# A change to a kernel

A Trainium2 kernel in raw Bass. Each change is traced through the code before it is run; then its result is given, and at the end why.

## The inputs

From the reference program:

~~~python
D_MODEL = 1024
BATCH = 1
SEQ = 1024
DEPTH = 2
N_MIXERS = 2
N_ATTN_LAYERS = (DEPTH + 1) // 2
N_POOL_LAYERS = DEPTH // 2
N_HEADS = 8
HEAD_DIM = D_MODEL // (2 * N_HEADS)
V_DIM = 2 * HEAD_DIM
QK_WIDTH = 2 * N_HEADS * HEAD_DIM
ROT_DIM = HEAD_DIM // 4
ROPE_THETA = 500000.0
Q_BLOCK = 128
SUBLN_EPS = 1e-5
POOL_WINDOWS = (2, 4, 8, 16)
N_POOL_GROUPS = len(POOL_WINDOWS)
POOL_GROUP_DIM = D_MODEL // N_POOL_GROUPS
N_GROUPS = 4
EXPERTS_PER_GROUP = 8
N_EXPERTS = N_GROUPS * EXPERTS_PER_GROUP
TOP_K = 2
D_EXPERT = D_MODEL // 2
MOE_BLOCK = 128
ROUTER_BIAS_SCALE = 0.01
DEEPNORM_ALPHA = (2 * DEPTH) ** 0.25
DEEPNORM_BETA = (8 * DEPTH) ** -0.25
LN_EPS = 1e-5
CHUNK = 64
EPS = 1e-6
ROPE_THETA_2 = 10000.0
RET_HEADS = 4
RET_HEAD_DIM = 64
RET_WIDTH = RET_HEADS * RET_HEAD_DIM
MLA_HEADS = 8
MLA_NOPE = 64
MLA_ROPE = 32
MLA_V = 64
MLA_WIDTH = MLA_HEADS * MLA_V
MLA_Q_RANK = 256
MLA_KV_RANK = 128
GLA_HEADS = 4
GLA_DK = 32
GLA_DV = 64
GLA_KWIDTH = GLA_HEADS * GLA_DK
def setup_inputs(seed=0):
    out = dict(first_inputs(seed))
    for name, value in second_inputs(seed + 1).items():
        if name != "x":
            out[name + "_2"] = value
    return out
def setup_inputs(seed=0):
    import zlib
    import numpy as np
    out = dict(_drawn_inputs(seed))
    spreads = {}
    factors = {'attn_lk1': 3.566,
     'attn_lq2': 4.2,
     'attn_sub_g': 4.379,
     'pool_scale': 6.112,
     'moe_b_grp_router': 6.973,
     'moe_b_exp_router': 5.045,
     'norm_w_2': 6.9,
     'ada_b_2': 2.87,
     'mla_q_norm_2': 8.0,
     'w_uq_2': 2.723,
     'mla_kv_norm_2': 8.0,
     'gla_b_g2_2': 8.0,
     'gla_norm_2': 8.0,
     'final_norm_2': 2.874}
    for name, (base, spread) in spreads.items():
        noise = np.random.default_rng([zlib.crc32(name.encode()), seed]).standard_normal(out[name].shape)
        drawn = base * np.exp(spread * noise) if base else spread * noise
        out[name] = jnp.asarray(drawn.astype(out[name].dtype))
    for name, factor in factors.items():
        out[name] = (out[name] * factor).astype(out[name].dtype)
    return out
~~~

## The kernel

This version passes the check below. Parts that the changes do not touch are left out, as marked.

~~~python
import math
from contextlib import ExitStack
import numpy as np
import concourse.bass as bass
from concourse import mybir
F32 = mybir.dt.float32
I32 = mybir.dt.int32
ALU = mybir.AluOpType
ACT = mybir.ActivationFunctionType
AX = mybir.AxisListType
P = 128
SEQ = 1024
D = 1024
TILES = SEQ // P
KC = D // P
HALF = 512
# ... lines 17 to 24 left out
RMS_EPS = 1e-6
# ... lines 26 to 34 left out
RH, RD = 4, 64
# ... lines 36 to 40 left out
COLS = {}
# ... lines 42 to 46 left out
IN_COLS = _at
NCHUNK = 6
CW = IN_COLS // NCHUNK
# ... lines 50 to 83 left out
class Phase:
# ... lines 85 to 94 left out
    def sem(self, name):
        s = self.nc.alloc_semaphore(f"{self.name}_{name}")
        self.sems.append(s)
        return s
# ... lines 99 to 103 left out
class Chain:
    def __init__(self, eng, sem, base=0):
        self.eng, self.sem, self.base, self.n = eng, sem, base, 0
    def __call__(self, ins):
        self.n += 1
        ins.then_inc(self.sem, 1)
        return ins
    def wait(self):
# ... lines 112 to 117 stand in the diff
def phase_qkv(nc, K, x, w_qkv, qkv, y=None):
    with Phase(nc, "qkv") as ph:
        w = ph.sb("w", [P, KC, QKV])
        xin = ph.sb("x", [P, D])
        xT = ph.sb("xT", [P, KC, P])
        row = ph.sb("row", [P, QKV])
# ... lines 124 to 130 stand in the diff
        with nc.Block() as block:
# ... lines 132 to 139 stand in the diff
                        sp.dma_start(y[b * P:(b + 1) * P, :], zero[:, :]).then_inc(zeroed, 16)
                def store(i):
                    sp.wait_ge(rot_done, i + 1)
                    sp.dma_start(rows(qkv, i), row[:, :]).then_inc(stored, 16)
                with sp.Fori(0, TILES - 1) as i:
                    sp.wait_ge(tp_ready, 2 * i + 2)
                    sp.dma_start(xin[:, :], rows(x, i + 1)).then_inc(x_in, 16)
                    store(i)
                store(TILES - 1)
                sp.wait_ge(stored, 16 * (TILES + 1))
# ... lines 150 to 155 left out
            def _(pe):
                with pe.Fori(0, TILES) as i:
                    pe.wait_ge(x_in, 16 * i + 16)
                    for b in range(2):
                        for k in range(4):
# ... lines 161 to 169 stand in the diff
                                                    start=(k == 0), stop=(k == KC - 1))
                        last.then_inc(acc_ready, 1)
            @block.scalar
            def _(act):
                for _ in range(NCHUNK):
                    act.sem_inc(row_ready, 1)
                act.sem_inc(stored, 16)
                with act.Fori(0, TILES) as i:
                    for b in range(2):
                        act.wait_ge(tp_ready, 2 * i + b + 1)
                        act.copy(xT[:, 4 * b:4 * b + 4, :], tp[:, b, :, :]).then_inc(xT_ready, 1)
                    for c in range(NCHUNK):
                        act.wait_ge(acc_ready, NCHUNK * i + c + 1)
                        if c == 0:
                            act.wait_ge(stored, 16 * i + 16)
# ... lines 185 to 204 left out
def phase_attention(nc, K, name, q, k, v, out, maps, dk, dv, mask, scale, lam_parts=None, sub_g=None):
# ... lines 206 to 210 left out
    with Phase(nc, name) as ph:
# ... lines 212 to 220 left out
        qk_in, v_in, tp_ready, tp_copied, s_ready, exp_done, bias_ready, a_ready, o_ready, o_done, stored, own = (
# ... lines 222 to 224 left out
        if diff:
# ... lines 226 to 232 left out
            l_in, l_sum, l_exp, ms_ready, rstd_ready, normed = (
                ph.sem(n) for n in ("l_in", "l_sum", "l_exp", "ms_ready", "rstd_ready", "normed"))
            out_ready = normed
        with nc.Block() as block:
# ... lines 237 to 339 left out
            def _(dve):
                dve.sem_inc(o_done, 1)
                dve.sem_inc(o_done, 1)
                first = 0
                if diff:
# ... lines 345 to 356 left out
                    first = ch.n
# ... lines 358 to 423 left out
def with_constants(nc, stack, consts, body):
    parts = constant_parts()
    width = sum(a.shape[1] for a in parts.values())
    held = stack.enter_context(nc.sbuf_tensor("constants", [P, width], F32))
# ... lines 428 to 441 left out
    def heads(base, width, ap=None):
# ... lines 443 to 445 left out
def layer_norm_steps(dve, ch, r, stats, mv, ms_ready):
# ... lines 447 to 452 left out
    dve.tensor_scalar(mv[:, 1:2], mv[:, 1:2], LN_EPS, None, ALU.add).then_inc(ms_ready, 1)
def phase_out_norm(nc, K, name, mix, w_out, h_in, g, b, w_gr, b_gr, w_er, b_er, h_out, logits):
    NL = GROUPS + EXPERTS
    with Phase(nc, name) as ph:
        w = ph.sb("w", [P, KC, D])
        wr = ph.sb("wr", [P, KC, NL])
        br = ph.sb("br", [P, NL])
        gb = ph.sb("gb", [P, 2, D])
        xin, res, r, hn = (ph.sb(n, [P, D]) for n in ("x", "res", "r", "hn"))
        xT, hT = ph.sb("xT", [P, KC, P]), ph.sb("hT", [P, KC, P])
        stats, mv = ph.sb("stats", [P, 2, 6]), ph.sb("mv", [P, 2])
        rstd, half = ph.sb("rstd", [P, 1]), ph.sb("half", [P, 1])
# ... lines 465 to 480 stand in the diff
                sp.dma_start(wr[:, :, 0:GROUPS], w_gr.rearrange("(k p) n -> p k n", p=P)).then_inc(small_in, 16)
                sp.dma_start(wr[:, :, GROUPS:NL], w_er.rearrange("(k p) n -> p k n", p=P)).then_inc(small_in, 16)
                sp.dma_start(br[:, 0:GROUPS], b_gr.partition_broadcast(P)).then_inc(small_in, 16)
                sp.dma_start(br[:, GROUPS:NL], b_er.partition_broadcast(P)).then_inc(small_in, 16)
                def turn(i, transposed):
                    sp.wait_ge(tp_ready, transposed)
                    sp.dma_start(xin[:, :], rows(mix, i + 1)).then_inc(x_in, 16)
                    sp.wait_ge(r_ready, 2 * i + 4)
                    sp.dma_start(res[:, :], rows(h_in, i + 1)).then_inc(res_in, 16)
                    sp.wait_ge(h_ready, i + 1)
                    sp.dma_start(rows(h_out, i), hn[:, :]).then_inc(stored, 16)
                turn(0, 2)
                with sp.Fori(1, TILES - 1) as i:
                    turn(i, 4 * i)
                sp.wait_ge(h_ready, TILES)
                sp.dma_start(rows(h_out, TILES - 1), hn[:, :]).then_inc(stored, 16)
                sp.wait_ge(stored, 16 * (TILES + 1))
            @block.tensor
            def _(pe):
                def transposes(src, n):
                    for bnk in range(2):
                        pe.wait_ge(tp_copied, 2 * n + bnk + 1)
                        for k in range(4):
                            last = nc.tensor.transpose(tp[:, bnk, k, :], src[:, (4 * bnk + k) * P:(4 * bnk + k + 1) * P], K["ident"])
                        last.then_inc(tp_ready, 1)
# ... lines 506 to 514 stand in the diff
                                                    start=(k == 0), stop=(k == KC - 1))
                        last.then_inc(acc_ready, 1)
                def route(i, n):
                    pe.wait_ge(h_ready, i + 1)
                    transposes(hn, n)
                    pe.wait_ge(small_in, 16 * 6)
                    pe.wait_ge(tp_copied, 2 * n + 4)
# ... lines 522 to 525 left out
                project(0, 0)
                with pe.Fori(1, TILES) as i:
# ... lines 528 to 581 left out
def phase_route(nc, K, name, logits, gates, dest_i, tok_i, blk_i, pairs_i):
    T = TILES
    NL = GROUPS + EXPERTS
    with Phase(nc, name) as ph:
# ... lines 586 to 591 left out
        em, em2, M1, M2, M, S, R, Q, q1, Dst, tmp = (t3(n) for n in (
# ... lines 593 to 619 left out
                nc.tensor.matmul(pr[:, :, :], K["before"], M[:, :, :], start=True, stop=False)
# ... lines 621 to 732 left out
def phase_experts(nc, K, name, h, w_gate, w_up, w_down, tok_i, blk_i, pairs_i, y):
    FC = DE // P
    with Phase(nc, name) as ph:
# ... lines 736 to 749 left out
        x_in, idx_ready, tp_ready, xT_ready, g_ready, gu_ready, silu_done, h_ready, hp_ready, hT_ready = (
            ph.sem(n) for n in ("x_in", "idx_ready", "tp_ready", "xT_ready", "g_ready", "gu_ready", "silu_done",
                                "h_ready", "hp_ready", "hT_ready"))
        y_ready, y_done = ph.sem("y_ready"), ph.sem("y_done")
        stored = [ph.sem(f"stored{u}") for u in range(2)]
# ... lines 755 to 789 left out
                def transposes(b, u):
                    pe.wait_ge(x_in, 16 * b + 16)
                    for bnk in range(2):
                        for k in range(4):
                            last = nc.tensor.transpose(tp[:, bnk, k, :], xg[:, u, (4 * bnk + k) * P:(4 * bnk + k + 1) * P], K["ident"])
                        last.then_inc(tp_ready, 1)
# ... lines 796 to 863 left out
def phase_combine(nc, K, name, h, y, gates, dest_i, g, b, out):
    with Phase(nc, name) as ph:
# ... lines 866 to 873 left out
        small_in, h_in, y_in, idx_ready, used, ms_ready, rstd_ready, h_scaled, h_ready, stored, own, gown = (
            ph.sem(n) for n in ("small_in", "h_in", "y_in", "idx_ready", "used", "ms_ready", "rstd_ready",
                                "h_scaled", "h_ready", "stored", "own", "gown"))
# ... lines 877 to 936 left out
def phase_pool(nc, K, h, w_in, w_grp, ls, mix):
# ... lines 938 to 940 left out
    with Phase(nc, "pool") as ph:
# ... lines 942 to 953 left out
        w_in_s, small_in, x_in, tp_ready, tp_copied, u_ready, u_copied, p_ready, y_ready, y_done, stored, own, padded = (
            ph.sem(n) for n in ("w_in", "small_in", "x_in", "tp_ready", "tp_copied", "u_ready", "u_copied", "p_ready",
                                "y_ready", "y_done", "stored", "own", "padded"))
        with nc.Block() as block:
# ... lines 958 to 973 left out
            def _(pe):
# ... lines 975 to 991 left out
                def outputs(g):
                    pe.wait_ge(p_ready, CG * (g + 1))
                    for t in range(TILES):
                        if t % 2 == 0:
                            pe.wait_ge(y_done, TILES // 2 * g + t // 2 + 1)
                        for k in range(CG):
                            last = nc.tensor.matmul(yp[:, t // 2 % 2, t % 2 * PG:(t % 2 + 1) * PG], pT[:, k, t * P:(t + 1) * P],
                                                    wg[:, g, k, :], start=(k == 0), stop=(k == CG - 1))
                        if t % 2:
                            last.then_inc(y_ready, 1)
# ... lines 1002 to 1025 left out
            def _(dve):
# ... lines 1027 to 1032 left out
                def window(ct):
                    g = ct // CG
                    dve.wait_ge(u_copied, 2 * ct + 4)
                    src, step, n = u[:, :], 1, 0
                    while step < POOL_WINDOWS[g]:
                        ch(dve.tensor_tensor(s[:, n % 2, PADW:], src[:, PADW:], src[:, PADW - step:PADW + SEQ - step], ALU.add))
                        ch.wait()
                        src, step, n = s[:, n % 2, :], 2 * step, n + 1
# ... lines 1041 to 1046 left out
                def outputs(g):
                    if g > 0:
                        dve.wait_ge(stored, 16 * g)
                    for t in range(0, TILES, 2):
                        dve.wait_ge(y_ready, TILES // 2 * g + t // 2 + 1)
                        dve.tensor_tensor(ysb[:, t:t + 2, :], yp[:, t // 2 % 2, :].rearrange("p (a c) -> p a c", a=2),
                                          lsb[:, g * PG:(g + 1) * PG].unsqueeze(1).to_broadcast([P, 2, PG]), ALU.mult).then_inc(y_done, 1)
# ... lines 1054 to 1061 left out
def phase_modulation(nc, K, name, c, ada_w, ada_b, norm_w, mod):
    with Phase(nc, name) as ph:
# ... lines 1064 to 1068 left out
        acc = ph.ps("acc", [P, NCHUNK, HALF])
        w_in, c_in, b_in, c_ready, c_act, acc_ready, own = (ph.sem(n) for n in (
# ... lines 1071 to 1111 left out
def phase_angles(nc, K, positions, tabs):
# ... lines 1113 to 1117 left out
    with Phase(nc, "angles") as ph:
# ... lines 1119 to 1122 left out
        p_in, own, r_ready, t_ready = (ph.sem(n) for n in ("p_in", "own", "r_ready", "t_ready"))
# ... lines 1124 to 1157 left out
def phase_project(nc, K, name, x, w_in, q_norm, w_uq, kv_norm, w_ukv, mod, tabs, proj, mq, mk, mkv):
    AB = 3
    with Phase(nc, name) as ph:
        w = ph.sb("w", [P, KC, IN_COLS])
        wq, wkv = ph.sb("wq", [P, 2, MH * MQ]), ph.sb("wkv", [P, D])
        ln = ph.sb("ln", [P, MQR + MKVR])
        xin, h = ph.sb("x", [P, D]), ph.sb("h", [P, D])
# ... lines 1165 to 1173 left out
        tp = ph.ps("tp", [P, 2, 4, P])
# ... lines 1175 to 1184 stand in the diff
        with nc.Block() as block:
# ... lines 1186 to 1193 stand in the diff
                sp.dma_start(wkv[:, :], w_ukv).then_inc(small_in, 16)
                def load(i):
                    sp.wait_ge(h_ready, i)
                    sp.dma_start(xin[:, :], rows(x, i)).then_inc(x_in, 16)
                def store_row(i):
                    sp.wait_ge(row_done, i + 1)
                    sp.dma_start(rows(proj, i), row[:, :]).then_inc(row_stored, 16)
                def store_mla(i):
                    sp.wait_ge(mla_done, i + 1)
                    for dst, src in ((mq, q_sb), (mk, k_sb), (mkv, kv_sb)):
                        sp.dma_start(rows(dst, i), src[:, :, :].rearrange("p h c -> p (h c)")).then_inc(mla_stored, 16)
                load(1)
                store_row(0)
                with sp.Fori(1, TILES - 1) as i:
                    load(i + 1)
                    store_row(i)
                    store_mla(i - 1)
                store_row(TILES - 1)
                store_mla(TILES - 2)
                store_mla(TILES - 1)
                sp.wait_ge(row_stored, 16 * (TILES + 1))
                sp.wait_ge(mla_stored, 48 * (TILES + 1))
            @block.gpsimd
            def _(pool):
                pool.memset(half[:, :], -0.5).then_inc(h_step, 1)
                pool.wait_ge(h_step, 1)
                def modulate(i):
                    ch = Chain(pool, h_step, 4 * i + 1)
                    pool.wait_ge(x_sq, i + 1)
                    settle(pool)
                    ch(pool.tensor_scalar(ss[:, 1:2], ss[:, 0:1], 1.0 / D, RMS_EPS, ALU.mult, ALU.add))
                    ch.wait()
                    ch(pool.tensor_tensor(rstd[:, :], ss[:, 1:2], half[:, 0:1], ALU.pow))
                    ch.wait()
                    if not (isinstance(i, int) and i == 0):
                        pool.wait_ge(tp_ready, 2 * i)
                    settle(pool)
                    ch(pool.tensor_scalar(h[:, :], xin[:, :], rstd[:, 0:1], None, ALU.mult))
                    ch.wait()
                    ch(pool.tensor_tensor(h[:, :], h[:, :], mod[:, 0, :], ALU.mult))
                    ch.wait()
                    pool.tensor_tensor(h[:, :], h[:, :], mod[:, 1, :], ALU.add).then_inc(h_ready, 1)
                def latent_power(i):
                    pool.wait_ge(ms_ready, i + 1)
# ... lines 1238 to 1268 stand in the diff
                        pe.wait_ge(lp_copied, 4 * i + c + 1)
                        if c < 2:
                            n = MH * MQ // 2
                            for k in range(2):
                                last = nc.tensor.matmul(lp[:, c % 2, 0:n], latT[:, k, :], wq[:, k, c * n:(c + 1) * n],
                                                        start=(k == 0), stop=(k == 1))
                        else:
# ... lines 1276 to 1285 stand in the diff
                act.sem_inc(tp_copied, 2)
                act.sem_inc(row_copied, AB)
                act.sem_inc(lp_copied, 2)
                act.sem_inc(row_stored, 16)
                act.sem_inc(mla_stored, 48)
                def square(i):
# ... lines 1292 to 1308 stand in the diff
                        dst = q_sb if c < 2 else kv_sb
# ... lines 1310 to 1321 stand in the diff
                def rotate(ch, r1, r2, o1, o2, cos, sin, t):
# ... lines 1323 to 1331 left out
                def angles(i, heads, step):
                    a = slice(i, i + 1) if isinstance(i, int) else bass.ds(i, 1)
# ... lines 1334 to 1390 left out
def phase_mix_out(nc, K, name, proj, mla_o, x, w_g2, b_g2, gla_norm, w_out, mod, final_norm, out):
    final = final_norm is not None
    with Phase(nc, name) as ph:
# ... lines 1394 to 1419 left out
        mT = ph.sb("mT", [P, KC, P])
        xr, xn = ph.sb("xr", [P, D]), ph.sb("xn", [P, D])
        if final:
            fn, junk = ph.sb("fn", [P, D]), ph.sb("junk", [P, D])
            fs, fr = ph.sb("fs", [P, 2]), ph.sb("fr", [P, 1])
        tA, tB, sc, pf = (ph.ps(n, [P, 4, P]) for n in ("tA", "tB", "sc", "pf"))
        u0, u1, op, acc = (ph.ps(n, [P, HALF]) for n in ("u0", "u1", "op", "acc"))
        S = {n: ph.sem(n) for n in (
            "w_in", "small_in", "row_in", "v_in", "x_in", "t_ready", "t_copied", "z_ready", "z_done", "mt_ready", "mt_copied",
            "acc_ready", "x_part", "kwt_ready", "kw_ready", "rs_ready", "gs_ready", "ar_ready", "ag_ready", "u_ready",
            "s_ready", "o_ready", "rk_ready", "ab_ready", "sg_ready", "cum_ready", "exps_ready", "q_ready", "silu_done",
            "zg_ready", "ms_ready", "rms_ready", "mix_ready", "o_copied", "xn_ready", "fs_ready", "fr_ready", "stored",
            "own", "res_own", "act_own", "pool_own", "kwt_done")}
        col = {n: row[:, a:b] for n, (a, b) in COLS.items()}
        scale_g = GDK ** -0.5
        with nc.Block() as block:
            @block.sync
            def _(sp):
# ... lines 1438 to 1447 left out
                def turn(i):
                    sp.wait_ge(S["zg_ready"], i + 1)
                    sp.wait_ge(S["rs_ready"], i + 1)
                    load_row(i + 1)
                    sp.wait_ge(S["mix_ready"], i + 1)
                    load_values(i + 1)
                load_row(0)
                load_values(0)
                sp.dma_start(g2[:, :], w_g2).then_inc(S["small_in"], 16)
                with nc.allow_non_contiguous_dma(reason="one bias per partition"):
                    sp.dma_start(bg[:, :], b_g2.rearrange("o (p a) -> p (o a)", a=1)).then_inc(S["small_in"], 16)
                sp.dma_start(gn[:, :], gla_norm.partition_broadcast(P)).then_inc(S["small_in"], 16)
                if final:
                    sp.dma_start(fn[:, :], final_norm.partition_broadcast(P)).then_inc(S["small_in"], 16)
                for k in range(KC):
                    sp.dma_start(w[:, k, :], w_out[k * P:(k + 1) * P, :]).then_inc(S["w_in"], 16)
# ... lines 1464 to 1472 stand in the diff
                sp.wait_ge(S["stored"], 16 * (TILES + 1))
            @block.gpsimd
            def _(pool):
# ... lines 1476 to 1480 left out
                pool.wait_ge(S["small_in"], 64 if final else 48)
                def final_power(i):
                    pool.wait_ge(S["fs_ready"], i + 1)
                    pool.tensor_tensor(fr[:, :], fs[:, 1:2], half[:, 0:1], ALU.pow).then_inc(S["fr_ready"], 1)
                def tile(i):
                    pool.wait_ge(S["row_in"], 16 * i + 16)
                    pool.tensor_tensor(rkw[:, :].rearrange("p (h c) -> p h c", h=RH), col["rk"].rearrange("p (h c) -> p h c", h=RH),
                                       K["rkw"].unsqueeze(2).to_broadcast([P, RH, RD]), ALU.mult).then_inc(S["rk_ready"], 1)
# ... lines 1489 to 1499 stand in the diff
                with pool.Fori(1, TILES) as i:
                    tile(i)
                if final:
                    final_power(TILES - 1)
            @block.tensor
            def _(pe):
                T, M = nc.tensor.transpose, nc.tensor.matmul
                def open_tile(i):
# ... lines 1508 to 1514 left out
                    pe.wait_ge(S["small_in"], 64 if final else 48)
                    pe.wait_ge(S["t_copied"], 3 * i + 3)
                    M(tB[:, 3, :], g2[:, :], ggT[:, :], start=True, stop=True).then_inc(S["z_ready"], 1)
                    for h in range(RH):
                        for c in range(2):
                            t = slice(c * CH, (c + 1) * CH)
# ... lines 1521 to 1527 stand in the diff
                            last = T(bank[:, k, :], mixed[:, (4 * b + k) * P:(4 * b + k + 1) * P], K["ident"])
# ... lines 1529 to 1540 stand in the diff
                        for h in range(GH):
                            for c in range(2):
                                t = slice(c * CH, (c + 1) * CH)
                                last = M(pf[t, 2 * n + h // 2, h % 2 * CH:(h % 2 + 1) * CH], k_[:, h, t], q_[:, t], start=True, stop=True)
                    last.then_inc(S["gs_ready"], 1)
                    pe.wait_ge(S["v_in"], 48 * i + 48)
                    pe.wait_ge(S["rk_ready"], 2 * i + 2)
                    pe.wait_ge(S["kw_ready"], i + 1)
                    for c in range(2):
                        t = slice(c * CH, (c + 1) * CH)
                        for p in range(2):
                            M((u0, u1)[c][:, p * P:(p + 1) * P], rkw[t, p * P:(p + 1) * P], vv[t, 0, p * P:(p + 1) * P],
# ... lines 1553 to 1558 stand in the diff
                    for c in range(2):
                        t = slice(c * CH, (c + 1) * CH)
                        for p in range(2):
                            M(op[t, p * P:(p + 1) * P], rqw[:, p, t], s_r[:, c, p, :], start=True, stop=False)
                            for h in (2 * p, 2 * p + 1):
                                M(op[t, h * RD:(h + 1) * RD], a_r[t, h, :], vv[t, 0, h * RD:(h + 1) * RD], start=False, stop=(h % 2 == 1))
                        M(op[t, 256:512], qpos[:, t], s_g[:, c, :], start=True, stop=False)
                        for h in range(GH):
                            last = M(op[t, 256 + h * GDV:256 + (h + 1) * GDV], a_g[t, h, :], vv[t, 1, h * GDV:(h + 1) * GDV],
# ... lines 1568 to 1580 stand in the diff
                    act.wait_ge(S["t_ready"], 2 * i + 1)
                    act.copy(rT[:, :, :], tA[:, 0:2, :])
                    for h in range(2):
                        r = slice(RD * h, RD * h + RD)
# ... lines 1585 to 1589 left out
                def mixed_copies(i):
                    for b, bank in enumerate((tA, tB)):
                        act.wait_ge(S["mt_ready"], 2 * i + b + 1)
                        act.copy(mT[:, 4 * b:4 * b + 4, :], bank[:, :, :]).then_inc(S["mt_copied"], 1)
# ... lines 1594 to 1606 left out
                def silus(i):
                    for n, (c, a) in enumerate((("rz", 0), ("mz", 256), ("gz", 768))):
                        width = COLS[c][1] - COLS[c][0]
                        act.activation(zs[:, a:a + width], col[c], ACT.Silu).then_inc(S["silu_done"], 1)
                act.sem_inc(S["stored"], 16)
# ... lines 1612 to 1615 left out
                with act.Fori(1, TILES) as i:
# ... lines 1617 to 1623 left out
            def _(dve):
# ... lines 1625 to 1652 stand in the diff
                    ch(dve.tensor_scalar(z[:, :], tB[:, 3, :], bg[:, 0:1], None, ALU.add))
                    ch.wait()
                    dve.sem_inc(S["z_done"], 1)
# ... lines 1656 to 1675 left out
                    ch(dve.tensor_tensor(kposm[:, :, :], kpos[:, :].unsqueeze(1).to_broadcast([P, GH, P]), hm, ALU.mult))
# ... lines 1677 to 1683 stand in the diff
                    ch(dve.tensor_copy(a_g[:, :, :], pf[:, 2:4, :].rearrange("p a (b c) -> p (a b) c", c=CH)))
# ... lines 1685 to 1695 left out
                    for c in range(2):
                        for p in range(2):
                            ch(dve.scalar_tensor_tensor(s_r[:, c + 1, p, :], s_r[:, c, p, :], K["ra"][:, p:p + 1], um_r[:, c, p, :], ALU.mult, ALU.add))
# ... lines 1699 to 1704 stand in the diff
                    ch(dve.tensor_tensor(osq[:, :, :], o[:, :, :], o[:, :, :], ALU.mult))
                    ch.wait()
                    ch(dve.reduce_sum(ms[:, :], osq[:, :, :], axis=AX.X))
                    ch.wait()
                    dve.tensor_scalar(ms[:, :], ms[:, :], 1.0 / 64, RMS_EPS, ALU.mult, ALU.add).then_inc(S["ms_ready"], 1)
# ... lines 1710 to 1715 left out
                    ch(dve.tensor_tensor(mixed[:, 0:256], o2[:, 0:256], zs[:, 0:256], ALU.mult))
# ... lines 1717 to 1722 stand in the diff
                ch.wait()
                dve.wait_ge(S["small_in"], 64 if final else 48)
                dve.wait_ge(S["pool_own"], 4)
# ... lines 1726 to 1732 stand in the diff
    qkv, mix, y = scratch("qkv", SEQ, QKV), scratch("mix", SEQ, D), scratch("y", BLOCKS * P, D)
    h = [scratch(f"h{n}", SEQ, D) for n in range(4)]
    proj, mla_o, x1 = scratch("proj", SEQ, IN_COLS), scratch("mla_o", SEQ, MH * MV), scratch("x1", SEQ, D)
    mq, mk, mkv = scratch("mq", SEQ, MH * MQ), scratch("mk", SEQ, MH * MQ), scratch("mkv", SEQ, MH * (NOPE + MV))
    with ExitStack() as stack:
# ... lines 1738 to 1742 left out
        mod, tabs = held("mod", [P, 3, D]), held("tabs", [P, 2, TILES, RD // 2])
        def moe_layer(K, l, mix_w, h_in, h_mid, h_out):
            r = slice(l, l + 1)
# ... lines 1746 to 1752 left out
        def body(K):
# ... lines 1754 to 1760 left out
            src = h[3]
            for l in range(2):
# ... lines 1763 to 1770 left out
                src = x1
# ... lines 1772 to 1793 left out
~~~

## The check

Each version is built for the chip and then run in the instruction-level simulator with its race detector on. The run must end, and the outputs must be finite and agree with the reference within bounds. A version can fail by a data race, a semaphore race, a deadlock, NaN or inf, wrong values, a read of memory that it has not written, or a refusal by the build. The simulator fills memory that was never written with NaN and refuses most reads of bytes that still belong to an earlier tile.

## Change 1, to the kernel above

~~~diff
--- before.py
+++ after.py
@@ -112,6 +112,9 @@
         self.eng.wait_ge(self.sem, self.base + self.n)
 def rows(ap, i):
     return ap[i * P:(i + 1) * P, :] if isinstance(i, int) else ap[bass.ds(i * P, P), :]
+def load_columns(eng, w, src, c, width, ready):
+    s = slice(c * width, (c + 1) * width)
+    eng.dma_start(w[:, :, s], src[:, s].rearrange("(k p) n -> p k n", p=P)).then_inc(ready, 16)
 SETTLED = []
 def settle(eng):
     eng.sem_inc(SETTLED[-1], 1)
@@ -124,7 +127,8 @@
         t1 = ph.sb("t1", [P, 4, 32, ROT // 2])
         tp = ph.ps("tp", [P, 2, 4, P])
         acc = ph.ps("acc", [P, NCHUNK, HALF])
-        w_in, x_in, tp_ready, xT_ready = (ph.sem(n) for n in ("w_in", "x_in", "tp_ready", "xT_ready"))
+        w_in = [ph.sem(f"w_in{c}") for c in range(NCHUNK)]
+        x_in, tp_ready, xT_ready = (ph.sem(n) for n in ("x_in", "tp_ready", "xT_ready"))
         acc_ready, row_ready, stored, rope = (ph.sem(n) for n in ("acc_ready", "row_ready", "stored", "rope"))
         rot_done, zero_set, zeroed = ph.sem("rot_done"), ph.sem("zero_set"), ph.sem("zeroed")
         zero = ph.sb("zero", [P, D])
@@ -132,8 +136,8 @@
             @block.sync
             def _(sp):
                 sp.dma_start(xin[:, :], x[0:P, :]).then_inc(x_in, 16)
-                for k in range(KC):
-                    sp.dma_start(w[:, k, :], w_qkv[k * P:(k + 1) * P, :]).then_inc(w_in, 16)
+                for c in range(NCHUNK):
+                    load_columns(sp, w, w_qkv, c, HALF, w_in[c])
                 sp.wait_ge(zero_set, 1)
                 if y is not None:
                     for b in range(EXPERTS, BLOCKS):
@@ -161,9 +165,9 @@
                             last = nc.tensor.transpose(tp[:, b, k, :], xin[:, (4 * b + k) * P:(4 * b + k + 1) * P],
                                                        K["ident"])
                         last.then_inc(tp_ready, 1)
-                    pe.wait_ge(w_in, 16 * KC)
                     pe.wait_ge(xT_ready, 2 * i + 2)
                     for c in range(NCHUNK):
+                        pe.wait_ge(w_in[c], 16)
                         pe.wait_ge(row_ready, NCHUNK * i + c + 1)
                         for k in range(KC):
                             last = nc.tensor.matmul(acc[:, c, :], xT[:, k, :], w[:, k, c * HALF:(c + 1) * HALF],
@@ -465,16 +469,17 @@
         tp = ph.ps("tp", [P, 2, 4, P])
         acc = ph.ps("acc", [P, 2, HALF])
         lg = ph.ps("lg", [P, 1, HALF])
-        w_in, small_in, x_in, res_in, tp_ready, tp_copied, acc_ready, r_ready = (ph.sem(n) for n in (
-            "w_in", "small_in", "x_in", "res_in", "tp_ready", "tp_copied", "acc_ready", "r_ready"))
+        w_in = [ph.sem(f"w_in{c}") for c in range(2)]
+        small_in, x_in, res_in, tp_ready, tp_copied, acc_ready, r_ready = (ph.sem(n) for n in (
+            "small_in", "x_in", "res_in", "tp_ready", "tp_copied", "acc_ready", "r_ready"))
         ms_ready, rstd_ready, h_scaled, h_ready, lg_ready, lg_done, stored, own, gown = (ph.sem(n) for n in (
             "ms_ready", "rstd_ready", "h_scaled", "h_ready", "lg_ready", "lg_done", "stored", "own", "gown"))
         with nc.Block() as block:
             @block.sync
             def _(sp):
                 sp.dma_start(xin[:, :], mix[0:P, :]).then_inc(x_in, 16)
-                for k in range(KC):
-                    sp.dma_start(w[:, k, :], w_out[k * P:(k + 1) * P, :]).then_inc(w_in, 16)
+                for c in range(2):
+                    load_columns(sp, w, w_out, c, HALF, w_in[c])
                 sp.dma_start(res[:, :], h_in[0:P, :]).then_inc(res_in, 16)
                 for n, row in enumerate((g, b)):
                     sp.dma_start(gb[:, n, :], row.partition_broadcast(P)).then_inc(small_in, 16)
@@ -506,9 +511,9 @@
                 def project(i, n):
                     pe.wait_ge(x_in, 16 * i + 16)
                     transposes(xin, n)
-                    pe.wait_ge(w_in, 16 * KC)
                     pe.wait_ge(tp_copied, 2 * n + 4)
                     for c in range(2):
+                        pe.wait_ge(w_in[c], 16)
                         pe.wait_ge(r_ready, 2 * i + c + 1)
                         for k in range(KC):
                             last = nc.tensor.matmul(acc[:, c, :], xT[:, k, :], w[:, k, c * HALF:(c + 1) * HALF],
@@ -1175,10 +1180,11 @@
         acc = ph.ps("acc", [P, AB, HALF])
         lt = ph.ps("lt", [P, 4, P])
         lp = ph.ps("lp", [P, 2, HALF])
-        names = ("w_in", "small_in", "x_in", "x_sq", "h_step", "h_ready", "tp_ready", "tp_copied", "acc_ready", "row_copied",
+        w_ready = [ph.sem(f"w_in{c}") for c in range(NCHUNK)]
+        names = ("small_in", "x_in", "x_sq", "h_step", "h_ready", "tp_ready", "tp_copied", "acc_ready", "row_copied",
                  "ms_ready", "lr_ready", "lat_ready", "lt_ready", "latT_ready", "lp_ready", "lp_copied", "row_done",
                  "row_stored", "mla_done", "mla_stored", "own")
-        (w_ready, small_in, x_in, x_sq, h_step, h_ready, tp_ready, tp_copied, acc_ready, row_copied, ms_ready, lr_ready,
+        (small_in, x_in, x_sq, h_step, h_ready, tp_ready, tp_copied, acc_ready, row_copied, ms_ready, lr_ready,
          lat_ready, lt_ready, latT_ready, lp_ready, lp_copied, row_done, row_stored, mla_done, mla_stored, own) = (
             ph.sem(n) for n in names)
         col = {n: row[:, a:b] for n, (a, b) in COLS.items()}
@@ -1186,8 +1192,8 @@
             @block.sync
             def _(sp):
                 sp.dma_start(xin[:, :], x[0:P, :]).then_inc(x_in, 16)
-                for k in range(KC):
-                    sp.dma_start(w[:, k, :], w_in[k * P:(k + 1) * P, :]).then_inc(w_ready, 16)
+                for c in range(NCHUNK):
+                    load_columns(sp, w, w_in, c, CW, w_ready[c])
                 sp.dma_start(ln[:, 0:MQR], q_norm.partition_broadcast(P)).then_inc(small_in, 16)
                 sp.dma_start(ln[:, MQR:], kv_norm.partition_broadcast(P)).then_inc(small_in, 16)
                 sp.dma_start(wq[:, :, :], w_uq.rearrange("(k p) n -> p k n", p=P)).then_inc(small_in, 16)
@@ -1238,31 +1244,32 @@
                     pool.tensor_tensor(lr[:, :], ms[:, :], half[:, :], ALU.pow).then_inc(lr_ready, 1)
                 modulate(0)
                 with pool.Fori(0, TILES - 1) as i:
+                    modulate(i + 1)
                     latent_power(i)
-                    modulate(i + 1)
                 latent_power(TILES - 1)
             @block.tensor
             def _(pe):
-                def project(i):
+                def transposes(i):
                     pe.wait_ge(h_ready, i + 1)
                     for b in range(2):
                         pe.wait_ge(tp_copied, 2 * i + b + 1)
                         for k in range(4):
                             last = nc.tensor.transpose(tp[:, b, k, :], h[:, (4 * b + k) * P:(4 * b + k + 1) * P], K["ident"])
                         last.then_inc(tp_ready, 1)
-                    pe.wait_ge(w_ready, 16 * KC)
-                    pe.wait_ge(tp_copied, 2 * i + 4)
-                    for c in range(NCHUNK):
+                def chunks(i, which):
+                    for c in which:
+                        pe.wait_ge(w_ready[c], 16)
                         pe.wait_ge(row_copied, NCHUNK * i + c + 1)
                         for k in range(KC):
                             last = nc.tensor.matmul(acc[:, c % AB, 0:CW], hT[:, k, :], w[:, k, c * CW:(c + 1) * CW],
                                                     start=(k == 0), stop=(k == KC - 1))
                         last.then_inc(acc_ready, 1)
-                def latents(i):
+                def latent_transposes(i):
                     pe.wait_ge(lat_ready, i + 1)
                     for k in range(3):
                         last = nc.tensor.transpose(lt[:, k, :], lat[:, k * P:(k + 1) * P], K["ident"])
                     last.then_inc(lt_ready, 1)
+                def latents(i):
                     pe.wait_ge(small_in, 64)
                     pe.wait_ge(latT_ready, i + 1)
                     for c in range(4):
@@ -1276,10 +1283,22 @@
                             last = nc.tensor.matmul(lp[:, c % 2, :], latT[:, 2, :], wkv[:, (c - 2) * HALF:(c - 1) * HALF],
                                                     start=True, stop=True)
                         last.then_inc(lp_ready, 1)
-                project(0)
-                with pe.Fori(1, TILES) as i:
-                    project(i)
-                    latents(i - 1)
+                def tile(i, first=False, last=False):
+                    pe.wait_ge(tp_copied, 2 * i + 4)
+                    chunks(i, range(NCHUNK - 1))
+                    if not last:
+                        transposes(i + 1)
+                    if not first:
+                        latent_transposes(i - 1)
+                    chunks(i, [NCHUNK - 1])
+                    if not first:
+                        latents(i - 1)
+                transposes(0)
+                tile(0, first=True)
+                with pe.Fori(1, TILES - 1) as i:
+                    tile(i)
+                tile(TILES - 1, last=True)
+                latent_transposes(TILES - 1)
                 latents(TILES - 1)
             @block.scalar
             def _(act):
@@ -1292,17 +1311,18 @@
                     act.wait_ge(x_in, 16 * i + 16)
                     act.activation(t1[:, :, :, :].rearrange("p a b c -> p (a b c)"), xin[:, :], ACT.Square,
                                    accum_out=ss[:, 0:1]).then_inc(x_sq, 1)
-                def row_chunks(i):
+                def transposed(i):
                     for b in range(2):
                         act.wait_ge(tp_ready, 2 * i + b + 1)
                         act.copy(hT[:, 4 * b:4 * b + 4, :], tp[:, b, :, :]).then_inc(tp_copied, 1)
-                    act.wait_ge(row_stored, 16 * i + 16)
-                    for c in range(NCHUNK):
+                def row_chunks(i, which):
+                    for c in which:
                         act.wait_ge(acc_ready, NCHUNK * i + c + 1)
                         act.copy(row[:, c * CW:(c + 1) * CW], acc[:, c % AB, 0:CW]).then_inc(row_copied, 1)
-                def latent_chunks(i):
+                def latents_transposed(i):
                     act.wait_ge(lt_ready, i + 1)
                     act.copy(latT[:, :, :], lt[:, 0:3, :]).then_inc(latT_ready, 1)
+                def latent_chunks(i):
                     act.wait_ge(mla_stored, 48 * i + 48)
                     for c in range(4):
                         act.wait_ge(lp_ready, 4 * i + c + 1)
@@ -1310,12 +1330,27 @@
                         n = MH // 2
                         act.copy(dst[:, c % 2 * n:(c % 2 + 1) * n, :],
                                  lp[:, c % 2, 0:n * dst.shape[-1]].rearrange("p (h c) -> p h c", h=n)).then_inc(lp_copied, 1)
+                def tile(i, first=False, last=False, squares=True):
+                    act.wait_ge(row_stored, 16 * i + 16)
+                    row_chunks(i, range(NCHUNK - 1))
+                    if not first:
+                        latents_transposed(i - 1)
+                    row_chunks(i, [NCHUNK - 1])
+                    if not last:
+                        transposed(i + 1)
+                    if squares:
+                        square(i + 2)
+                    if not first:
+                        latent_chunks(i - 1)
                 square(0)
-                row_chunks(0)
-                with act.Fori(1, TILES) as i:
-                    square(i)
-                    row_chunks(i)
-                    latent_chunks(i - 1)
+                transposed(0)
+                square(1)
+                tile(0, first=True)
+                with act.Fori(1, TILES - 2) as i:
+                    tile(i)
+                tile(TILES - 2, squares=False)
+                tile(TILES - 1, last=True, squares=False)
+                latents_transposed(TILES - 1)
                 latent_chunks(TILES - 1)
             @block.vector
             def _(dve):
@@ -1464,9 +1499,9 @@
                 sp.dma_start(xr[:, :], rows(x, 0)).then_inc(S["x_in"], 16)
                 turn(0)
                 with sp.Fori(1, TILES - 1) as i:
+                    turn(i)
                     store(i - 1)
                     sp.dma_start(xr[:, :], rows(x, i)).then_inc(S["x_in"], 16)
-                    turn(i)
                 store(TILES - 2)
                 sp.dma_start(xr[:, :], rows(x, TILES - 1)).then_inc(S["x_in"], 16)
                 store(TILES - 1)
@@ -1489,11 +1524,11 @@
                     pool.wait_ge(S["t_copied"], 3 * i + 1)
                     pool.tensor_tensor(rqw[:, :, :], rT[:, :, :], K["rqw"].rearrange("p (a c) -> p a c", a=2),
                                        ALU.mult).then_inc(S["rk_ready"], 1)
-                    if final and not (isinstance(i, int) and i == 0):
-                        final_power(i - 1)
                     pool.wait_ge(S["silu_done"], 3 * i + 3)
                     g = zs[:, 768:].rearrange("p (h c) -> p h c", h=GH)
                     pool.tensor_tensor(g, g, gn[:, :].unsqueeze(1).to_broadcast([P, GH, GDV]), ALU.mult).then_inc(S["zg_ready"], 1)
+                    if final and not (isinstance(i, int) and i == 0):
+                        final_power(i - 1)
                     pool.wait_ge(S["ms_ready"], i + 1)
                     pool.tensor_tensor(rs[:, :], ms[:, :], half[:, :], ALU.pow).then_inc(S["rms_ready"], 1)
                 tile(0)
@@ -1521,7 +1556,7 @@
                             last = M(sc[t, h // 2, h % 2 * CH:(h % 2 + 1) * CH], rkT[:, h, t], rT[:, h // 2, t],
                                      start=True, stop=True)
                     last.then_inc(S["rs_ready"], 1)
-                def project(i):
+                def mixed_transposes(i):
                     pe.wait_ge(S["mix_ready"], i + 1)
                     for b, bank in enumerate((tA, tB)):
                         for k in range(4):
@@ -1529,12 +1564,12 @@
                         last.then_inc(S["mt_ready"], 1)
                     pe.wait_ge(S["w_in"], 16 * KC)
                     pe.wait_ge(S["mt_copied"], 2 * i + 2)
-                    for c in range(2):
-                        pe.wait_ge(S["x_part"], 2 * i + c + 1)
-                        for k in range(KC):
-                            last = M(acc[:, :], mT[:, k, :], w[:, k, c * HALF:(c + 1) * HALF], start=(k == 0), stop=(k == KC - 1))
-                        last.then_inc(S["acc_ready"], 1)
-                def close_tile(i):
+                def project(i, c):
+                    pe.wait_ge(S["x_part"], 2 * i + c + 1)
+                    for k in range(KC):
+                        last = M(acc[:, :], mT[:, k, :], w[:, k, c * HALF:(c + 1) * HALF], start=(k == 0), stop=(k == KC - 1))
+                    last.then_inc(S["acc_ready"], 1)
+                def scores_and_updates(i):
                     pe.wait_ge(S["q_ready"], i + 1)
                     T(sc[:, 2, :], kwT[:, :], K["ident"]).then_inc(S["kwt_ready"], 1)
                     for n, (k_, q_) in enumerate(((knegm, qpos), (kposm, qneg))):
@@ -1553,6 +1588,7 @@
                               start=True, stop=True)
                         last = M((u0, u1)[c][:, 256:512], kw[t, :], vv[t, 1, :], start=True, stop=True)
                     last.then_inc(S["u_ready"], 1)
+                def outputs(i):
                     pe.wait_ge(S["ar_ready"], i + 1)
                     pe.wait_ge(S["ag_ready"], i + 1)
                     pe.wait_ge(S["s_ready"], i + 1)
@@ -1568,13 +1604,19 @@
                                      start=False, stop=(h == GH - 1))
                     last.then_inc(S["o_ready"], 1)
                 open_tile(0)
-                close_tile(0)
+                scores_and_updates(0)
+                outputs(0)
                 with pe.Fori(1, TILES) as i:
                     open_tile(i)
                     pe.wait_ge(S["z_done"], i + 1)
-                    project(i - 1)
-                    close_tile(i)
-                project(TILES - 1)
+                    mixed_transposes(i - 1)
+                    project(i - 1, 0)
+                    scores_and_updates(i)
+                    project(i - 1, 1)
+                    outputs(i)
+                mixed_transposes(TILES - 1)
+                project(TILES - 1, 0)
+                project(TILES - 1, 1)
             @block.scalar
             def _(act):
                 def copies(i):
@@ -1625,28 +1667,33 @@
                 dve.sem_inc(S["x_part"], 1)
                 n_res = 5 if final else 2
                 n_tile = 31
-                def residual(i):
-                    ch = Chain(dve, S["res_own"], n_res * i)
-                    dve.wait_ge(S["x_in"], 16 * i + 16)
-                    dve.wait_ge(S["stored"], 16 * i + 16)
-                    for c in range(2):
-                        s = slice(c * HALF, (c + 1) * HALF)
-                        dve.wait_ge(S["acc_ready"], 2 * i + c + 1)
-                        dve.tensor_tensor(xn[:, s], acc[:, :], mod[:, 2, s], ALU.mult).then_inc(S["x_part"], 1)
-                        dve.wait_ge(S["x_part"], 2 * i + c + 2)
-                        ch(dve.tensor_tensor(xn[:, s], xn[:, s], xr[:, s], ALU.add))
-                    ch.wait()
+                def residual(i, c):
+                    ch = Chain(dve, S["res_own"], n_res * i + c)
+                    if c == 0:
+                        dve.wait_ge(S["x_in"], 16 * i + 16)
+                        dve.wait_ge(S["stored"], 16 * i + 16)
+                    s = slice(c * HALF, (c + 1) * HALF)
+                    dve.wait_ge(S["acc_ready"], 2 * i + c + 1)
+                    dve.tensor_tensor(xn[:, s], acc[:, :], mod[:, 2, s], ALU.mult).then_inc(S["x_part"], 1)
+                    dve.wait_ge(S["x_part"], 2 * i + c + 2)
+                    ch(dve.tensor_tensor(xn[:, s], xn[:, s], xr[:, s], ALU.add))
+                    if c == 1:
+                        ch.wait()
+                        if final:
+                            ch(dve.tensor_tensor(junk[:, :], xn[:, :], xn[:, :], ALU.mult))
+                            ch.wait()
+                            ch(dve.reduce_sum(fs[:, 0:1], junk[:, :], axis=AX.X))
+                            ch.wait()
+                            dve.tensor_scalar(fs[:, 1:2], fs[:, 0:1], 1.0 / D, RMS_EPS, ALU.mult, ALU.add).then_inc(S["fs_ready"], 1)
+                        else:
+                            dve.sem_inc(S["xn_ready"], 1)
+                def finish(i):
                     if final:
-                        ch(dve.tensor_tensor(junk[:, :], xn[:, :], xn[:, :], ALU.mult))
-                        ch.wait()
-                        ch(dve.reduce_sum(fs[:, 0:1], junk[:, :], axis=AX.X))
-                        ch.wait()
-                        dve.tensor_scalar(fs[:, 1:2], fs[:, 0:1], 1.0 / D, RMS_EPS, ALU.mult, ALU.add).then_inc(S["fs_ready"], 1)
+                        ch = Chain(dve, S["res_own"], n_res * i + 4)
                         dve.wait_ge(S["fr_ready"], i + 1)
                         ch(dve.scalar_tensor_tensor(xn[:, :], xn[:, :], fr[:, 0:1], fn[:, :], ALU.mult, ALU.mult))
                         ch.wait()
-                    assert ch.n == n_res
-                    dve.sem_inc(S["xn_ready"], 1)
+                        dve.sem_inc(S["xn_ready"], 1)
                 def tile(i):
                     ch = Chain(dve, S["own"], n_tile * i + 1)
                     dve.wait_ge(S["z_ready"], i + 1)
@@ -1677,7 +1724,7 @@
                     ch.wait()
                     dve.sem_inc(S["q_ready"], 1)
                     if not isinstance(i, int):
-                        residual(i - 1)
+                        residual(i - 1, 0)
                     dve.wait_ge(S["kwt_ready"], i + 1)
                     dve.tensor_copy(kw[:, :], sc[:, 2, :]).then_inc(S["kw_ready"], 1)
                     dve.wait_ge(S["gs_ready"], i + 1)
@@ -1699,6 +1746,8 @@
                         ch(dve.scalar_tensor_tensor(s_g[:, c + 1, :], s_g[:, c, :], elast[:, c:c + 1], um_g[:, c, :], ALU.mult, ALU.add))
                         ch.wait()
                     dve.sem_inc(S["s_ready"], 1)
+                    if not isinstance(i, int):
+                        residual(i - 1, 1)
                     dve.wait_ge(S["o_ready"], i + 1)
                     ch(dve.tensor_copy(o[:, :, :], op[:, :].rearrange("p (h c) -> p h c", h=8)))
                     ch.wait()
@@ -1717,6 +1766,8 @@
                     ch(dve.tensor_tensor(mixed[:, 768:], o2[:, 256:], zs[:, 768:], ALU.mult))
                     ch.wait()
                     dve.sem_inc(S["mix_ready"], 1)
+                    if not isinstance(i, int):
+                        finish(i - 1)
                     assert ch.n == n_tile, ch.n
                 ch = Chain(dve, S["own"])
                 ch(dve.tensor_copy(past[:, :, :], K["past"].unsqueeze(1).to_broadcast([P, GH, CH])))
@@ -1726,7 +1777,9 @@
                 tile(0)
                 with dve.Fori(1, TILES) as i:
                     tile(i)
-                residual(TILES - 1)
+                residual(TILES - 1, 0)
+                residual(TILES - 1, 1)
+                finish(TILES - 1)
 def program(nc, A, consts, out):
     def scratch(name, *shape):
         return nc.dram_tensor(f"scratch_{name}", shape, F32, kind="Internal").ap()
~~~

### Trace

1. Hunks in order.
 - `load_columns`: new DMA helper, one column slab of `w` per call.
 - `phase_qkv`: `w_in` becomes six semaphores; weights arrive in 512-column slabs; the PE wait moves inside the chunk loop.
 - `phase_out_norm`: the same with two semaphores.
 - `phase_project`, loads: `w_ready` becomes a list of six, slabs of `CW`.
 - `phase_project`, Pool: `modulate(i + 1)` now precedes `latent_power(i)`.
 - `phase_project`, PE: split into `transposes`, `chunks`, `latent_transposes`, `latents`, `tile`; touches `tp`, `acc`, `lt`, `lp`.
 - `phase_project`, ACT: split likewise; `square(i + 2)` moves ahead of `latent_chunks(i - 1)`; touches `t1`, `ss`, `hT`, `row`, `latT`, `q_sb`, `kv_sb`.
 - `phase_mix_out`: `turn(i)` before `store(i - 1)`; `final_power` later; PE `project` and `close_tile` split; DVE `residual` split into two halves and `finish`.

2. Slab loads: is `w[:, :, s]` from `src[:, s].rearrange("(k p) n -> p k n", p=P)` legal? The SBUF side keeps partitions in dim 0, and k and n step along the row. The k reordering is on the DRAM side. `wr[:, :, 0:GROUPS]` is loaded in the same form. In qkv, six slabs of 512 cover the 3072 columns read by `w[:, k, c * HALF:(c + 1) * HALF]`.

3. Does a single wait of 16 cover one slab? Each slab has its own semaphore, and the Trainium skill's DMA page says that the full increment of 16 means all the data has landed, while a semaphore shared by DMAs in flight can mislead. `pe.wait_ge(w_in[c], 16)` stands before the first matmul of chunk c. The slabs are loaded once, so later trips pass immediately. The same holds for `phase_out_norm` and for `w_ready[c]`.

4. `phase_project`, is `hT` overwritten too early? In ACT `tile(0)`, `transposed(1)` comes after `row_chunks(0, [5])`, which waits `acc_ready >= 6`. PE raises that with the last matmul of chunk 5 of tile 0, and matmuls complete in program order, so all readers of the old `hT` are done. PE for tile 1 waits `tp_copied >= 6`: 2 preset plus 4 copies. Closed.

5. Pool, first trips. `modulate(0)` needs `x_sq >= 1`; then `modulate(1)` needs `x_sq >= 2` and `tp_ready >= 2`. ACT runs `square(0)`, `transposed(0)`, `square(1)`, so both arrive. `Chain(pool, h_step, 4 * i + 1)` still has four counted steps per call. `latent_power(0)` then follows, which needs `ms_ready >= 1`.

6. ACT `square` versus the loads: who supplies `x_in`? `square(i)` waits `x_in >= 16 * i + 16`. Only SP raises it: once before the weights for tile 0, then in `load(i)`. The unchanged SP order is: `load(1)`, `store_row(0)`; trip 1: `load(2)`, `store_row(1)`, `store_mla(0)`; trip 2: `load(3)`, `store_row(2)`, `store_mla(1)`; and so on.

7. ACT `tile(0)`: chunks 0 to 5, `transposed(1)`, then `square(2)`, which needs `x_in >= 48`, that is `load(2)`. SP reaches `load(2)` after `store_row(0)`, and `row_done >= 1` depends on row copies ACT has already made. Its latent part, if any, needs `latent_power(0)`, behind `modulate(1)`, whose `x_sq >= 2` came from `square(1)`. `load(2)` also needs `h_ready >= 2`, from that same `modulate(1)`. No cycle here, and `first=True` skips `latent_chunks`.

8. ACT `tile(1)`, the first trip of `act.Fori(1, TILES - 2)`: chunks 0 to 4, `latents_transposed(0)`, chunk 5, `transposed(2)`, then `square(3)`, then `latent_chunks(0)`. `square(3)` needs `x_in >= 64`. The increments before that are tile 0, `load(1)` and `load(2)`, 48 in all, so `load(3)` must be issued first.

9. Can SP issue `load(3)`? It lies in SP trip 2, behind `store_mla(0)` at the end of trip 1. `store_mla(0)` begins with `sp.wait_ge(mla_done, 1)` and then stores `q_sb`, `k_sb` and `kv_sb` for tile 0. Their contents come from `latent_chunks(0)`: its `act.copy(dst[...], lp[...])` with `dst = q_sb if c < 2 else kv_sb` is the copy that fills two of the three and raises `lp_copied`.

10. Could `mla_done` reach 1 without `latent_chunks(0)`? The DVE lines that raise it are left out. The printed ACT presets touch `tp_copied`, `row_copied`, `lp_copied`, `row_stored` and `mla_stored`, not `mla_done`. The role of the semaphore is to announce tile 0's finished latents; raised before the copies, it would let SP store unwritten `q_sb`. The passing order, `square(i)`, `row_chunks(i)`, `latent_chunks(i - 1)`, agrees: there `square(3)` followed `latent_chunks(1)`, so `mla_done >= 1` could always come.

11. The cycle is therefore: ACT at `square(3)` waits for `x_in` 64; SP waits for `mla_done` 1 before `load(3)`; the finishing of tile 0's latents needs `latent_chunks(0)`; that stands behind `square(3)` on ACT's queue. ACT executes in program order, so it cannot skip ahead, and SP's wait blocks its stream. PE does not break it: it may fill both `lp` banks (`lp_copied` preset 2) and then waits for `lp_copied >= 3`. No timing changes this.

12. `t1` and `ss`: `square` writes `ss[:, 0:1]` only after its load, which waits for the previous `h_ready`, so Pool has read it. `t1` may have users in left-out DVE lines; this stays undecided.

13. `phase_mix_out`. `turn(1)` needs `zg_ready`, `rs_ready` and `mix_ready` of 2, all raised in tile 1. `store(0)` then follows `finish(0)`, which stands after `mix_ready` in DVE's tile 1. `residual(0, 0)` waits `x_in >= 16`, already issued before the loop. `residual(1, 0)` in tile 2 needs 32, issued after `store(0)`. Does `final_power(0)` block Pool? It needs `fs_ready >= 1`, raised in `residual(0, 1)`, which PE feeds with `project(0, 1)` before `outputs(1)`, and `finish` comes later still. No cycle is seen.

14. `residual` counting: for final, c=0 makes one chained step, c=1 makes three, at bases `5i` and `5i + 1`; `finish` starts at `5i + 4` and makes the fifth. For the other layer the steps are two, and `n_res` is 2. The counts agree.

15. Weighing: the slab loads and the `phase_mix_out` reordering trace clean, and `t1` is open. The cycle of step 11 arises in the first `phase_project` at the first looped ACT tile, on every schedule. The forecast is a deadlock among ACT, SP and DVE, with `square(i + 2)` moved ahead of `latent_chunks(i - 1)` while SP still loads tile i + 2 behind `store_mla(i - 1)`.

Verdict before the run: it deadlocks (chance of passing: 4 in 100).

### Result

The version deadlocked.

~~~text
DeadlockException: Deadlock detected!
simulate(): machine quiescent with 11 timeline(s) still parked — deadlock:
  Core 0: ACT waits for SP, SP waits for DVE, DVE waits for ACT.
  The program has branches, so an instruction said to be still to come may never run.
  Core 0: ACT is stuck at I-5160 (Activation, kernel.py:1312): project0_x_in (Sem108) is 48 and must be >= 64. SP I-4661 (DMACopy, kernel.py:1203) adds 16 on each pass of its loop, and SP is stuck in that loop at I-9113.
  Core 0: SP is stuck at I-9113 (FusedRegOps, just before kernel.py:1210): project0_mla_done (Sem125) is 0 and must be >= 1. DVE I-5397 (EventSemaphore, just before kernel.py:1358) would add 1, but comes 15 instructions after I-9132, where DVE is stuck; 1 more instruction would add to it.
  Core 0: DVE is stuck at I-9132 (FusedRegOps, just before kernel.py:1358): project0_lp_copied (Sem122) is 2 and must be >= 6. ACT I-5173 (TensorCopy, kernel.py:1331) would add 1, but comes 3 instructions after I-5160, where ACT is stuck; 15 more instructions would add to it.
  Core 0: PL is stuck at I-4724 (EventSemaphore, just before kernel.py:1230): project0_x_sq (Sem109) is 3 and must be >= 4. ACT I-5160 (Activation, kernel.py:1312) would add 1, b
~~~

## Trying a fix

Step 11 found this. ACT's `x_in` 48 below 64 is `square(3)`; SP's `mla_done` 0 below 1 is `store_mla(0)` ahead of `load(3)`; DVE's `lp_copied` 2 below 6 needs `latent_chunks(0)`. Run those copies before `square(i + 2)`. The message is cut at PL.

~~~diff
--- before.py
+++ after.py
@@ -1339,8 +1339,8 @@
                     if not last:
                         transposed(i + 1)
+                    if not first:
+                        latent_chunks(i - 1)
                     if squares:
                         square(i + 2)
-                    if not first:
-                        latent_chunks(i - 1)
                 square(0)
                 transposed(0)
~~~

The four copies of `latent_chunks(i - 1)` now precede `square(i + 2)`, so `store_mla(i - 1)` can proceed and SP reaches `load(i + 2)`. The copies need `latent_power(i - 1)`, behind `modulate(i)`, whose square ended ACT tile i - 2. PE's `transposes(i + 1)` needs only `square(i + 1)`, from tile i - 1. No count changes. Left-out DVE uses of `t1` or `lat`, or a later fault in `phase_mix_out`, remain the risk; passing is likelier than not. Chance of passing: 77 in 100.

The patched version passed the check.

The run confirms that the copies before `square(i + 2)` end the deadlock and that nothing behind it fails; `t1` and `lat` were left-out risks, and the patched version was not run on a chip. It cures the fault, giving up only the square's place ahead of the latent copies: `square(i + 2)` still follows `latent_chunks(i - 1)` directly, where before change 1 `square(i + 1)` did. SP's load order might be mended instead. "needs only `square(i + 1)`" is false: `tp_copied` is awaited too, and `modulate(i + 1)`, which raises the awaited `h_ready`, stands behind `latent_power(i - 1)` on Pool. For i = 1, `square(1)` precedes `tile(0)`.

## Why change 1 failed

The rule comes from the code: each engine runs its stream in order, so work on which a load depends may not stand behind its own engine's wait for that load. Before the change, `square(i)` opened each ACT trip, after the previous trip's latent copies.

A chip would hang too (not run): the Trainium skill's page on debugging hangs names unsatisfiable semaphore waits as a cause.

The trace in hindsight. Steps 8 to 11 decided it, and they hold.

Step 10 rested partly on left-out DVE lines, inferring that `mla_done` follows the latent copies; the message confirms it, since DVE is stuck before its increment. In step 13 the order of `store(0)` behind `finish(0)` rests on left-out lines of `store`, and it bears only on the `final` layer: otherwise `xn_ready` is raised in `residual(0, 1)`.

The doubt about `t1` in step 12 is settled, as far as the check goes, for the patched version's ACT order.

To carry over. When an engine's wait for a load is moved ahead of other work in its stream, check that the engine issuing the load does not first wait, directly or through another engine, for that work; trace the first looped trip with semaphore totals.
